# FFN norm weight spread into PSUM by TensorE instead of per-tile SBUF broadcast loads, with the related sync-queue loads and waits removed

A Trainium2 kernel in raw Bass, reviewed for correctness before it was run.

## The reference

~~~python
import math
import jax
import jax.numpy as jnp
from jax import lax
import numpy as np
D_MODEL = 1024
BATCH = 1
SEQ = 1024
DEPTH = 1
DEC_BATCH = 8
DEC_SEQ = 4
PAST_LEN = 4096
PAGE_SIZE = 128
MIX_WIDTH = D_MODEL
ATTN_HEADS = 8
ATTN_KV_HEADS = 2
HEAD_DIM = 64
GQA_GROUP = ATTN_HEADS // ATTN_KV_HEADS
ATTN_WIDTH = ATTN_HEADS * HEAD_DIM
KV_WIDTH = ATTN_KV_HEADS * HEAD_DIM
WINDOW = 128
ATTN_BLOCK = WINDOW
ATTN_SCALE = HEAD_DIM ** -0.5
REL_BUCKETS = 32
REL_MAX_DIST = WINDOW
HG_WIDTH = MIX_WIDTH - ATTN_WIDTH
HG_HEADS = 4
HG_DK = HG_WIDTH // HG_HEADS
HG_DV = HG_WIDTH // HG_HEADS
HG_CHUNK = 64
PEER_HEADS = 8
PEER_NKEYS = 128
PEER_EXPERTS = PEER_NKEYS * PEER_NKEYS
PEER_DKEY = 256
PEER_HALF = PEER_DKEY // 2
PEER_TOPK = 16
PEER_BLOCK = 128
EPS = 1e-6
IN_WIDTH = ATTN_WIDTH + 2 * KV_WIDTH + 4 * HG_WIDTH
SPLITS = [ATTN_WIDTH, ATTN_WIDTH + KV_WIDTH, ATTN_WIDTH + 2 * KV_WIDTH,
          ATTN_WIDTH + 2 * KV_WIDTH + HG_WIDTH, ATTN_WIDTH + 2 * KV_WIDTH + 2 * HG_WIDTH,
          ATTN_WIDTH + 2 * KV_WIDTH + 3 * HG_WIDTH]
F32 = jnp.float32
kernel_name = 'hymba_swa_hgrn2_peer_step'
def rmsnorm(x, w):
    xf = x.astype(F32)
    y = xf * lax.rsqrt(jnp.mean(xf * xf, axis=-1, keepdims=True) + EPS)
    return (y * w.astype(F32)).astype(x.dtype)
def t5_bucket(dist):
    n = jnp.maximum(dist, 0)
    max_exact = REL_BUCKETS // 2
    nf = jnp.maximum(n, 1).astype(F32)
    large = max_exact + (jnp.log(nf / max_exact) / math.log(REL_MAX_DIST / max_exact)
                         * (REL_BUCKETS - max_exact)).astype(jnp.int32)
    large = jnp.minimum(large, REL_BUCKETS - 1)
    return jnp.where(n < max_exact, n, large)
def rel_bias(dist, table):
    q_len, k_len = dist.shape
    b = table.astype(F32)[t5_bucket(dist)]
    return jnp.transpose(b, (2, 0, 1)).reshape(ATTN_KV_HEADS, GQA_GROUP, q_len, k_len)
def sink_softmax(s, mask, sinks):
    sink = sinks.astype(F32).reshape(ATTN_KV_HEADS, GQA_GROUP, 1, 1)
    s = jnp.where(mask, s, -jnp.inf)
    m = jnp.maximum(jnp.max(s, axis=-1, keepdims=True), sink)
    p = jnp.exp(s - m)
    return p / (jnp.sum(p, axis=-1, keepdims=True) + jnp.exp(sink - m))
def swa_prompt(q, k, v, sinks, rel_table):
    bsz, seq = q.shape[:2]
    nb = seq // ATTN_BLOCK
    qb = q.reshape(bsz, nb, ATTN_BLOCK, ATTN_KV_HEADS, GQA_GROUP, HEAD_DIM)
    kb = k.reshape(bsz, nb, ATTN_BLOCK, ATTN_KV_HEADS, HEAD_DIM)
    vb = v.reshape(bsz, nb, ATTN_BLOCK, ATTN_KV_HEADS, HEAD_DIM)
    pad = ((0, 0), (1, 0), (0, 0), (0, 0), (0, 0))
    kk = jnp.concatenate([jnp.pad(kb[:, :-1], pad), kb], axis=2)
    vv = jnp.concatenate([jnp.pad(vb[:, :-1], pad), vb], axis=2)
    s = jnp.einsum('bnqhgd,bnkhd->bnhgqk', qb, kk).astype(F32) * ATTN_SCALE
    dist = (jnp.arange(ATTN_BLOCK)[:, None] + ATTN_BLOCK) - jnp.arange(2 * ATTN_BLOCK)[None, :]
    kpos = jnp.arange(nb)[:, None] * ATTN_BLOCK - ATTN_BLOCK + jnp.arange(2 * ATTN_BLOCK)[None, :]
    mask = ((dist >= 0) & (dist <= WINDOW))[None] & (kpos >= 0)[:, None, :]
    p = sink_softmax(s + rel_bias(dist, rel_table), mask[:, None, None], sinks)
    o = jnp.einsum('bnhgqk,bnkhd->bnqhgd', p, vv.astype(F32))
    return o.reshape(bsz, seq, ATTN_WIDTH)
def swa_sample(q, k, v, k_buf, v_buf, sinks, rel_table):
    bsz, t = q.shape[:2]
    wb = k_buf.shape[1]
    kk = jnp.concatenate([k_buf.astype(k.dtype), k], axis=1)
    vv = jnp.concatenate([v_buf.astype(v.dtype), v], axis=1)
    qg = q.reshape(bsz, t, ATTN_KV_HEADS, GQA_GROUP, HEAD_DIM)
    s = jnp.einsum('bqhgd,bkhd->bhgqk', qg, kk).astype(F32) * ATTN_SCALE
    dist = (wb + jnp.arange(t))[:, None] - jnp.arange(wb + t)[None, :]
    mask = (dist >= 0) & (dist <= WINDOW)
    p = sink_softmax(s + rel_bias(dist, rel_table), mask, sinks)
    o = jnp.einsum('bhgqk,bkhd->bqhgd', p, vv.astype(F32)).reshape(bsz, t, ATTN_WIDTH)
    return o, kk[:, t:], vv[:, t:]
def hgrn2_chunked(q, k, logf, v, s0, chunk):
    bsz, t = q.shape[:2]
    n = t // chunk
    def split(a):
        a = a.reshape(bsz, n, chunk, HG_HEADS, a.shape[-1])
        return jnp.transpose(a, (1, 0, 3, 2, 4))
    idx = jnp.arange(chunk)
    causal = (idx[:, None] >= idx[None, :])[:, :, None]
    def step(state, inp):
        qc, kc, gc, vc = inp
        b = jnp.cumsum(gc, axis=-2)
        dec = jnp.exp(jnp.where(causal, b[:, :, :, None, :] - b[:, :, None, :, :], -jnp.inf))
        a = jnp.einsum('bhtk,bhtsk,bhsk->bhts', qc, dec, kc)
        o = jnp.einsum('bhts,bhsv->bhtv', a, vc) + jnp.einsum('bhtk,bhkv->bhtv', qc * jnp.exp(b), state)
        b_last = b[:, :, -1:, :]
        state = jnp.exp(b_last[:, :, 0, :])[..., None] * state + jnp.einsum(
            'bhsk,bhsv->bhkv', kc * jnp.exp(b_last - b), vc)
        return state, o
    s_new, o = lax.scan(step, s0, (split(q), split(k), split(logf), split(v)))
    o = jnp.transpose(o, (1, 0, 3, 2, 4)).reshape(bsz, t, HG_HEADS, HG_DV)
    return o, s_new
def peer(x2d, w_q, sub_keys, u, v):
    n_tok, d = x2d.shape
    nblk = -(-n_tok // PEER_BLOCK)
    xp = jnp.pad(x2d, ((0, nblk * PEER_BLOCK - n_tok), (0, 0))).reshape(nblk, PEER_BLOCK, d)
    keys = sub_keys.astype(F32)
    def blk(xb):
        qry = (xb @ w_q).astype(F32).reshape(PEER_BLOCK, PEER_HEADS, 2, PEER_HALF)
        sc = jnp.einsum('thcd,hcnd->thcn', qry, keys)
        sv, si = lax.top_k(sc, PEER_TOPK)
        cand = sv[:, :, 0, :, None] + sv[:, :, 1, None, :]
        cidx = si[:, :, 0, :, None] * PEER_NKEYS + si[:, :, 1, None, :]
        fv, fi = lax.top_k(cand.reshape(PEER_BLOCK, PEER_HEADS, PEER_TOPK * PEER_TOPK), PEER_TOPK)
        eidx = jnp.take_along_axis(cidx.reshape(PEER_BLOCK, PEER_HEADS, PEER_TOPK * PEER_TOPK), fi, axis=-1)
        gate = jax.nn.softmax(fv, axis=-1)
        ue = u[eidx]
        ve = v[eidx]
        act = jax.nn.gelu(jnp.einsum('thkd,td->thk', ue, xb).astype(F32), approximate=False)
        return jnp.einsum('thk,thkd->td', (gate * act).astype(xb.dtype), ve)
    y = lax.map(blk, xp).reshape(nblk * PEER_BLOCK, d)
    return y[:n_tok]
def decoder_layer(x, cache, lb, norm_mix_w, w_in, sinks, rel_table, hg_norm_w, w_o,
                  norm_ffn_w, peer_w_q, peer_sub_keys, peer_u, peer_v):
    bsz, t, _ = x.shape
    xn = rmsnorm(x, norm_mix_w)
    proj = xn @ w_in
    q_a, k_a, v_a, q_h, f_h, i_h, g_h = jnp.split(proj, SPLITS, axis=-1)
    q_a = q_a.reshape(bsz, t, ATTN_HEADS, HEAD_DIM)
    k_a = k_a.reshape(bsz, t, ATTN_KV_HEADS, HEAD_DIM)
    v_a = v_a.reshape(bsz, t, ATTN_KV_HEADS, HEAD_DIM)
    if cache is None:
        attn = swa_prompt(q_a, k_a, v_a, sinks, rel_table)
        wb = min(WINDOW, t)
        k_new, v_new = k_a[:, t - wb:], v_a[:, t - wb:]
        s0 = jnp.zeros((bsz, HG_HEADS, HG_DK, HG_DV), F32)
    else:
        k_buf, v_buf, s_prev = cache
        attn, k_new, v_new = swa_sample(q_a, k_a, v_a, k_buf, v_buf, sinks, rel_table)
        s0 = s_prev.astype(F32)
    fgate = lb + (1.0 - lb) * jax.nn.sigmoid(f_h.astype(F32))
    heads = lambda a: a.reshape(bsz, t, HG_HEADS, -1)
    o_h, s_new = hgrn2_chunked(heads(jax.nn.silu(q_h.astype(F32))), heads(1.0 - fgate),
                               heads(jnp.log(fgate)), heads(i_h.astype(F32)), s0,
                               math.gcd(t, HG_CHUNK))
    o_h = o_h * lax.rsqrt(jnp.mean(o_h * o_h, axis=-1, keepdims=True) + EPS)
    o_h = o_h.reshape(bsz, t, HG_WIDTH) * hg_norm_w.astype(F32) * jax.nn.silu(g_h.astype(F32))
    mix = jnp.concatenate([attn.astype(x.dtype), o_h.astype(x.dtype)], axis=-1) @ w_o
    h = x + mix
    hn = rmsnorm(h, norm_ffn_w)
    y = h + peer(hn.reshape(bsz * t, D_MODEL), peer_w_q, peer_sub_keys, peer_u, peer_v).reshape(bsz, t, D_MODEL)
    return y, k_new.astype(x.dtype), v_new.astype(x.dtype), s_new.astype(x.dtype)
def setup_inputs(seed: int = 0) -> dict:
    key = jax.random.key(seed)
    ks = jax.random.split(key, 18)
    def nrm(k, shape, scale):
        return jax.random.normal(k, shape, F32) * scale
    win_buf = min(WINDOW, PAST_LEN)
    return {
        'x_prompt': nrm(ks[0], (BATCH, SEQ, D_MODEL), 1.0),
        'x_sample': nrm(ks[1], (DEC_BATCH, DEC_SEQ, D_MODEL), 1.0),
        'cache_k_win': nrm(ks[2], (DEPTH, DEC_BATCH, win_buf, ATTN_KV_HEADS, HEAD_DIM), 1.0),
        'cache_v_win': nrm(ks[3], (DEPTH, DEC_BATCH, win_buf, ATTN_KV_HEADS, HEAD_DIM), 1.0),
        'state_hgrn': nrm(ks[4], (DEPTH, DEC_BATCH, HG_HEADS, HG_DK, HG_DV), 0.5),
        'norm_mix_w': 1.0 + nrm(ks[5], (DEPTH, D_MODEL), 0.02),
        'w_in': nrm(ks[6], (DEPTH, D_MODEL, IN_WIDTH), D_MODEL ** -0.5),
        'attn_sinks': nrm(ks[7], (DEPTH, ATTN_HEADS), 0.5),
        'rel_bias_table': nrm(ks[8], (REL_BUCKETS, ATTN_HEADS), 0.5),
        'hg_lb': nrm(ks[9], (DEPTH + 1, HG_WIDTH), 0.1),
        'hg_norm_w': 1.0 + nrm(ks[10], (DEPTH, HG_WIDTH), 0.02),
        'w_o': nrm(ks[11], (DEPTH, MIX_WIDTH, D_MODEL), MIX_WIDTH ** -0.5),
        'norm_ffn_w': 1.0 + nrm(ks[12], (DEPTH, D_MODEL), 0.02),
        'peer_w_q': nrm(ks[13], (DEPTH, D_MODEL, PEER_HEADS * PEER_DKEY), D_MODEL ** -0.5),
        'peer_sub_keys': nrm(ks[14], (DEPTH, PEER_HEADS, 2, PEER_NKEYS, PEER_HALF), PEER_HALF ** -0.5),
        'peer_u': nrm(ks[15], (DEPTH, PEER_EXPERTS, D_MODEL), D_MODEL ** -0.5),
        'peer_v': nrm(ks[16], (DEPTH, PEER_EXPERTS, D_MODEL), 0.5),
        'norm_final_w': 1.0 + nrm(ks[17], (D_MODEL,), 0.02),
    }
def reference(x_prompt, x_sample, cache_k_win, cache_v_win, state_hgrn, norm_mix_w, w_in,
              attn_sinks, rel_bias_table, hg_lb, hg_norm_w, w_o, norm_ffn_w, peer_w_q,
              peer_sub_keys, peer_u, peer_v, norm_final_w):
    lower_bounds = jnp.cumsum(jax.nn.softmax(hg_lb.astype(F32), axis=0), axis=0)
    xp, xs = x_prompt, x_sample
    kp_l, vp_l, sp_l, ks_l, vs_l, ss_l = [], [], [], [], [], []
    for l in range(DEPTH):
        weights = (lower_bounds[l], norm_mix_w[l], w_in[l], attn_sinks[l], rel_bias_table, hg_norm_w[l],
                   w_o[l], norm_ffn_w[l], peer_w_q[l], peer_sub_keys[l], peer_u[l], peer_v[l])
        xp, kp, vp, sp = decoder_layer(xp, None, *weights)
        xs, ksm, vsm, ssm = decoder_layer(xs, (cache_k_win[l], cache_v_win[l], state_hgrn[l]), *weights)
        kp_l.append(kp)
        vp_l.append(vp)
        sp_l.append(sp)
        ks_l.append(ksm)
        vs_l.append(vsm)
        ss_l.append(ssm)
    y_prompt = rmsnorm(xp, norm_final_w)
    y_sample = rmsnorm(xs, norm_final_w)
    return (y_prompt, y_sample, jnp.stack(kp_l), jnp.stack(vp_l), jnp.stack(sp_l),
            jnp.stack(ks_l), jnp.stack(vs_l), jnp.stack(ss_l))
_drawn_inputs = setup_inputs
def setup_inputs(seed=0):
    import zlib
    import numpy as np
    out = dict(_drawn_inputs(seed))
    spreads = {}
    factors = {'attn_sinks': 25.521, 'norm_final_w': 8.105}
    for name, (base, spread) in spreads.items():
        noise = np.random.default_rng([zlib.crc32(name.encode()), seed]).standard_normal(out[name].shape)
        drawn = base * np.exp(spread * noise) if base else spread * noise
        out[name] = jnp.asarray(drawn.astype(out[name].dtype))
    for name, factor in factors.items():
        out[name] = (out[name] * factor).astype(out[name].dtype)
    return out
~~~

## The kernel before

This version passed the check below.

Parts that the change does not touch are left out, as marked.

~~~python
from contextlib import ExitStack
import numpy as np
import concourse.bass as bass
from concourse import mybir
F32 = mybir.dt.float32
I32 = mybir.dt.int32
U32 = mybir.dt.uint32
U8 = mybir.dt.uint8
BF16 = mybir.dt.bfloat16
ALU = mybir.AluOpType
ACT = mybir.ActivationFunctionType
AX = mybir.AxisListType
P = 128
D = 1024
DC = D // P
SEQ, DEC_B, DEC_T = 1024, 8, 4
NS = DEC_B * DEC_T
TILES = SEQ // P
TOK = SEQ + NS
HEADS, KV, DH = 8, 2, 64
GRP = HEADS // KV
SCALE = DH ** -0.5
HG = 4
BUCKETS, WINDOW = 32, 128
NEG = -1.0e30
CHUNKS = 22
C_Q, C_K, C_V, C_QH, C_F, C_I, C_G = 0, 4, 5, 6, 10, 14, 18
PH, TOPK = 8, 16
PICKS = PH * TOPK
WIDE, NARROW = 4, 4
FLAT = WIDE * TOPK
CANDS = FLAT + (TOPK - WIDE) * NARROW
LEVELS = [64, 32, 16, 8, 4, 2, 1]
NL = len(LEVELS) + 1
LOWEST = -3.0e38
EPS = 1e-6
RING = 15
U_SETS = {0: (0, 1, 2, 3, 12), 1: (8,), 4: (9, 10)}
V_SETS = {0: (4, 5, 6, 7, 14, 13), 4: (11,)}
V_LAG = 2
DIAGS = 3
ACTS = 16
SUM_LAG = 2
SIDE, SIDE_LAG, GATES_AT_HAND = P, 3, 8
SGRP = P // NS
S_OFF = (C_G + 4 - 1) * NS
S_NEXT = S_OFF + D + NS
# ... lines 48 to 50 left out
LATER = 2 * CHUNKS
BLOCK_AT = {-1: [96 + 2 * b for b in range(10)],
# ... lines 53 to 56 left out
FOLD_AT = [40 + 2 * c for c in range(2 * PH)]
EARLY = {5: (0, 1), 6: (2, 3, 4), 7: (5, 6, 7, 8), 8: (9, 10, 11, 12), 9: (13,), 10: (14, 15), 11: (16, 17), 12: (18,),
         13: (19,), 14: (20, 21, 22), 15: (23, 24), 16: (25, 26), 17: (27, 28, 29), 18: (30, 31), 19: (32, 33), 20: (34,), 21: (35, 36)}
FIRST_LEFT = 37
SKEW = 3 * P
ORDER = [0, 1, 2, 3, 4, TILES, 5, 6, 7]
TURN_AFTER = [1, 3, 5, 7, 9, 11, 13]
BIAS_AFTER = [1, 3]
SKIP_M = 14
STATE_AT = [0, 2, 4, 7, 9, 11, 14, 16]
MIX, TURN, SCALED, SUMMED, SQUARED, NORMED, NORM_TURN, NORM_KEPT = range(1000, 1008)
W_O, SCORE, KEPT, TOP, CAND, PLACES, CAND_TOP, SPLIT, ONE_HOT, GATE, PICK = range(1100, 2200, 100)
def late_times(mix, w_o, summed, score, kept, top, cand, cand_top, split, one_hot, pick):
    t = {MIX: mix, TURN: mix + 1, SCALED: mix + 2, SUMMED: summed, SQUARED: summed + 1, NORM_TURN: summed + 1,
         NORM_KEPT: summed + 2, NORMED: summed + 3, CAND: cand, PLACES: cand + 1, SPLIT: split, GATE: split + 2, PICK: pick}
# ... lines 72 to 78 left out
TIMES_FIRST = {k: k for k in range(59)} | late_times(
    56, lambda c: 59 + c // 2, 67, lambda c: 72 + 3 * c // 4, lambda g: 78 + 6 * g, lambda g, x: 79 + 6 * g + x,
    99, lambda j: 100 + 2 * j, 108, 110, 117)
TIMES_NEAR = {k: k for k in range(28)} | {20: 9, 29: 13, 30: 14} | {k: k - 10 for k in range(32, 56)} | late_times(
    46, lambda c: 49 + c // 2, 58, lambda c: 63 + 3 * c // 4, lambda g: 69 + 6 * g, lambda g, x: 70 + 6 * g + 2 * x,
    92, lambda j: 94 + 3 * j, 106, 107, 114)
TIMES_FAR = {1: -34, 4: -22, 6: -19, 8: -16, 10: -9, 20: -7, 12: -6, 14: -4, 16: -3, 17: -2, 18: -1, 19: 0, 29: 1, 21: 2,
# ... lines 86 to 88 left out
TIMES_SAMPLE = {1: -24, 5: -22, 2: -18, 4: -15, 6: -13, 7: -12, 10: -11, 9: -10, 11: -8, 12: -6, 13: -4, 14: -2, 17: -1, 15: 0,
# ... lines 90 to 137 left out
U_SLOTS = ring_table(U_SETS)
V_SLOTS = ring_table(V_SETS)
# ... lines 140 to 147 left out
def build(nc, a):
    proj = nc.dram_tensor("proj", (TILES, P, CHUNKS, P), F32, kind="Internal").ap()
    skewed = nc.dram_tensor("skewed", (HEADS * P * SKEW,), F32, kind="Internal").ap()
    proj_s = nc.dram_tensor("proj_s", (P, CHUNKS, NS), F32, kind="Internal").ap()
    xn_dram = nc.dram_tensor("xn_dram", (P, DC * PASS3), F32, kind="Internal").ap()
    ctx = ExitStack()
    with ctx:
        def sb(name, shape, dt=F32):
            return ctx.enter_context(nc.sbuf_tensor(name, shape, dt))
        def sem(name):
            return ctx.enter_context(nc.semaphore(name))
# ... lines 159 to 178 left out
        ps = ctx.enter_context(nc.psum_tensor("ps", [P, 8, 512], F32))
        Y = [ps[:, 0, :], ps[:, 1, :]]
        F = [ps[:, 4 + n, :] for n in range(4)]
        hn_u = ps[:, 2:4, :].rearrange("p b x -> p (b x)")
        SCORE_BANK = (2, 3, 0, 1)
# ... lines 184 to 193 left out
        rmax, nmax, den, esink = vec(GRP), vec(HEADS), vec(HEADS), vec(HEADS)
        decay, ssq4 = vec(HG), vec(HG)
        ssq, rstd = vec(1), vec(1)
        ssq_y, rstd_y = vec(1), vec(1)
        gsum, iota16 = vec(PH), vec(TOPK)
        tsel, tab_rep, bsel = vec(DEC_T), vec(HEADS), vec(DEC_B)
        fold = vec(NS)
        staged_s = vec(NS)
        assert taken[0] <= 200
        names = """consts_in w_o_in w_q_in x_a0 x_a1 masks_in masks_kept a_root a_scaled a_turned a_kept w_a0 w_a1 w_a2 w_a3 w_b0 w_b1
            i_turned i_kept g_turned g_kept keys_in m_mm m_kept_a m_kept_v bias_mm bias_kept bias_out bias_in wp_done kept proj_out0 proj_out1 block kept_b proj_out proj_out_odd
            ident_in parked xn_in table_in
            x_in proj_in w_ffn_in w_fin_in kv_shifted turned kept_ig v_kept
            scores s_masked p_ready p_turned p_kept pv mix_attn
            hg_f hg_ln hg_k lev_d lev_e lev_q lev_mm lev_kept
            qe_exp qe_ready kd_d kd_exp kd_ready kd_turned kd_kept hg_out s_new rms_root mix_ready
            mix_turned mix_kept h_mm h_ready ssq_root rstd_ready h_turned h_t_kept hn_taken
            sc_mm sc_kept gate_d gate_exp topk_done
            sc_done y_taken y_root y_ready y_out
            dots diag_ready vsum side_sum gate_moved own_dve own_act rows_written
            caches_in cache_out out_kv k7_turned k7_kept set_up lb_shifted lb_exp s_turned s_tab_ready s_bias_mm s_bias_kept
            st_in0 st_in1 st_in2 st_out0 st_out1 st_out2 kdm_ready st_mm st_new ot_kept ot_turned o_kept""".split()
        S = {n: sem(n) for n in names}
        row_in = [sem(f"row_in{n}") for n in range(RING)]
        ring = rows[:, :].rearrange("p (r d) -> p r d", d=D)
# ... lines 219 to 251 left out
        xn_3 = rows[:, 12 * D - DC * PASS3:12 * D]
        staged_odd = rows[:, 7 * D:7 * D + PASS3]
        staged_s_odd = rows[:, 7 * D + PASS3:7 * D + PASS2]
        wp = [rows[:, (12 + n) * D:(13 + n) * D].rearrange("p (c n) -> p c n", c=DC) for n in range(2)]
        wp_later = [bias[:, n * D:(n + 1) * D].rearrange("p (c n) -> p c n", c=DC) for n in range(2)]
        w_first = wp + [w_o[:, n, :].rearrange("p (c n) -> p c n", c=DC) for n in range(2)]
        xn_first = xn_3_first.rearrange("p (c t) -> p c t", c=DC)
        place_of = {0: (xn_1, 0), 1: (xn_1, P), 2: (xn_2, 0), 3: (xn_2, P), 4: (xn_2, 2 * P), TILES: (xn_2, 3 * P),
                    5: (xn_first, 0), 6: (xn_first, P), 7: (xn_first, 2 * P)}
        table = resid[1][0:BUCKETS + 1, :].rearrange("p (h q) -> p h q", h=HEADS)
        bucket_of = resid[0][0:BUCKETS + 1, 0:SKEW]
        replicated = [r2[:, 0:4 * SKEW], bias[:, 0:4 * SKEW]]
        w_ffn = [rows[:, 14 * D:15 * D] if f == 0 else r3[:, :] for f in range(TILES + 1)]
        w_fin = r2[:, D:2 * D]
        y_squares = [r2[:, D:2 * D] if w < TILES - 1 else r2[:, 0:D] for w in range(TILES + 1)]
        kc_t = bias[:, 0:D]
        vc = bias[:, D:2 * D].rearrange("p (b x) -> p b x", b=DEC_B)
        s_probs = r2[:, 0:D + NS]
        s_probs_t = [r2[:, D + NS + c * P:D + NS + (c + 1) * P] if c < 7 else
                     r1[:, S_NEXT + 652 + (c - 7) * P:S_NEXT + 652 + (c - 6) * P] for c in range(9)]
        s_mask = r1[:, S_OFF:S_NEXT]
        s_bias = r1[:, S_NEXT:S_NEXT + 264].rearrange("p (g j) -> p g j", g=KV)
        s_oh = r1[:, S_NEXT + 264:S_NEXT + 396]
        s_tab = r1[:, S_NEXT + 396:S_NEXT + 652]
        k7_out, k_s_out = staged[:, 0:P], staged[0:NS, P:2 * P]
# ... lines 277 to 289 left out
        def _(sp):
# ... lines 291 to 301 left out
            token_tile(0)
            sp.dma_start(ident[:, :], a["ident"]).then_inc(S["ident_in"], 16)
            sp.dma_start(w_mix, a["norm_mix_t"]).then_inc(S["ident_in"], 16)
            token_tile(1)
            sp.dma_start(masks, a["level_masks"]).then_inc(S["masks_in"], 16)
            for dst, src in ((mix_scale[:, 4:8], "hg_norm_t"), (lb_in, "hg_lb_t"), (sinks, "sinks"), (sinks_s, "sinks_s"),
                             (iota16, "iota16"), (tsel, "tsel"), (tab_rep, "table_rep"), (bsel, "bsel"), (fold, "fold")):
                sp.dma_start(dst, a[src]).then_inc(S["consts_in"], 16)
            sp.dma_start(w_ffn_t, a["norm_ffn"][0, :].rearrange("(c p) -> p c", p=P), allow_slow_non_contiguous=True).then_inc(S["consts_in"], 16)
            sp.dma_start(table[0:BUCKETS, :, :], a["table"]).then_inc(S["table_in"], 16)
            sp.dma_start(bucket_of, a["bucket_of"]).then_inc(S["table_in"], 16)
# ... lines 313 to 322 left out
            for part in (6, 7):
                cs = slice(2 * part, 2 * part + 2)
                sp.dma_start(w_sc[:, cs, :], w_q_t[:, cs, :]).then_inc(S["w_q_in"], 16)
            sp.wait_ge(S["a_kept"], 2 * (TILES + 1))
            sp.dma_start(xn_dram, xn_3_first).then_inc(S["parked"], 16)
            sp.wait_ge(S["masks_kept"], 1)
            sp.wait_ge(S["wp_done"], CHUNKS)
            sp.dma_start(w_o[:, :, :], a["w_o"].rearrange("(c p) n -> p c n", p=P)).then_inc(S["w_o_in"], 16)
            def finish(w):
                if w < TILES - 1:
                    sp.wait_ge(S["y_root"], w + 1)
                    sp.dma_start(w_fin, a["norm_final"]).then_inc(S["w_fin_in"], 16)
                sp.wait_ge(S["y_ready"], w + 1)
                sp.dma_start(a["y_sample"] if is_sample(w) else y_tiles[w], resid[w % 2][0:ntok(w), :]).then_inc(S["y_out"], 16)
            def load_w_ffn(f):
                sp.wait_ge(S["topk_done"], f + 1)
                sp.dma_start(w_ffn[f], a["norm_ffn"]).then_inc(S["w_ffn_in"], 16)
            def load_proj(f):
                sp.wait_ge(S["sc_done"], f)
                if f == 1:
                    for j in range(2):
                        sp.wait_ge(S[f"proj_out{j}"], 16 * (CHUNKS // 2))
                if f == 2:
                    sp.wait_ge(S["proj_out_odd"], stores_before(CHUNKS, True))
                    sp.wait_ge(S["proj_out"], stores_before(CHUNKS))
                if f == 5:
                    sp.wait_ge(S["proj_out"], stores_before(LATER))
                sp.dma_start(pj, proj[f, :, 0:CHUNKS - 1, :]).then_inc(S["proj_in"], 16)
                if f == 2:
                    load_w_ffn(f - 1)
                sp.wait_ge(S["kv_shifted"], f + 1)
                sp.dma_start(k_t[:, 1, :], proj[f, :, CHUNKS - 1, :]).then_inc(S["proj_in"], 16)
                if f >= 2 and f - 2 in BLOCK_AT:
                    sp.wait_ge(S["block"], blocks_before(f - 1, 0))
                    load_bias()
            def load_sample(f):
                sp.wait_ge(S["sc_done"], f)
                sp.wait_ge(S["s_new"], f)
                sp.dma_start(spj, proj_s[:, 0:CHUNKS - 1, :]).then_inc(S["proj_in"], 16)
                sp.dma_start(s_mask, a["s_mask"]).then_inc(S["caches_in"], 16)
                sp.dma_start(s_oh, a["s_onehot"]).then_inc(S["caches_in"], 16)
                sp.dma_start(a["v_win_prompt"], v_n[:, 1, :]).then_inc(S["out_kv"], 16)
                sp.dma_start(a["state_prompt"], state[:, :, :]).then_inc(S["out_kv"], 16)
                sp.wait_ge(S["k7_kept"], 1)
                sp.dma_start(k_t[:, 1, 0:NS], proj_s[:, CHUNKS - 1, :]).then_inc(S["proj_in"], 16)
                sp.dma_start(a["k_win_prompt"], k7_out).then_inc(S["out_kv"], 16)
            def load_caches():
# ... lines 370 to 374 left out
            def sample_caches(f):
                sp.wait_ge(S["v_kept"], f + 2)
                for b in range(DEC_B):
                    sp.dma_start(a["k_win_sample"][b, WINDOW - DEC_T:WINDOW, :],
# ... lines 379 to 398 left out
            for p in periods:
# ... lines 400 to 404 left out
                sample = f is not None and is_sample(f)
                if sample:
                    sample_caches(f)
                if w is not None:
                    finish(w)
                    if sample:
                        sample_state(2)
                    sp.wait_ge(S["y_out"], 16 * w + 16)
                if f is not None:
                    if f == 0:
                        sp.wait_ge(S["bias_mm"], 2)
                    sp.dma_start(resid[f % 2][0:ntok(f), :], a["x_sample"] if sample else x_tiles[f]).then_inc(S["x_in"], 16)
                    if f == 0:
                        sp.dma_start(w_ffn[f], a["norm_ffn"]).then_inc(S["w_ffn_in"], 16)
                    if f == TILES - 1:
                        sp.wait_ge(S["h_ready"], f + 1)
                        load_caches()
                    if sample:
                        sample_states()
                    elif is_sample(f + 1):
                        load_sample(f + 1)
                    else:
                        load_proj(f + 1)
                    if f >= 2:
                        load_w_ffn(f)
                    if sample:
                        sp.dma_start(w_fin, a["norm_final"]).then_inc(S["w_fin_in"], 16)
            sp.wait_ge(S["y_out"], 16 * (TILES + 1))
            sp.wait_ge(S["out_kv"], 16 * (3 + 2 * DEC_B))
            sp.wait_ge(S["cache_out"], 32)
        @block.gpsimd
        def _(pool):
            def store_1(c, j):
                nc.gpsimd.dma_start(proj[1, :, place(c), :], staged_1[j]).then_inc(S[f"proj_out{j}"], 16)
            def gather_u(g, k):
                slot, earlier, use = U_SLOTS[PICKS * g + k]
                if use == 1 and slot in (12, 13):
                    pool.wait_ge(S["block"], len(BLOCK_AT[-1]))
                if earlier is not None:
                    pool.wait_ge(S["dots"], earlier + 1)
                nc.gpsimd.indirect_dma_start(
                    ring[:, slot, :], None, a["peer_u"],
                    bass.IndirectOffsetOnAxis(ap=idx[g % 2][:, k:k + 1], axis=0), engine_sem=S["rows_written"])\
                    .then_inc(row_in[slot], 16)
            def gather_v(g, k):
                slot, earlier, use = V_SLOTS[PICKS * g + k]
                if use == 1 and slot in (12, 13):
                    pool.wait_ge(S["block"], len(BLOCK_AT[-1]))
                if use == 1 and slot == 14:
                    pool.wait_ge(S["hn_taken"], 1)
                if use == 1 and slot == 7:
                    pool.wait_ge(S["proj_out_odd"], stores_before(len(BLOCK_AT[-1]), True))
                if earlier is not None:
                    pool.wait_ge(S["vsum"], earlier + 1)
                    if earlier < PICKS:
                        pool.wait_ge(S["side_sum"], earlier + 1)
                nc.gpsimd.indirect_dma_start(
                    ring[:, slot, :], None, a["peer_v"],
                    bass.IndirectOffsetOnAxis(ap=idx[g % 2][:, k:k + 1], axis=0), engine_sem=S["rows_written"])\
                    .then_inc(row_in[slot], 16)
            for n in range(4):
                nc.gpsimd.dma_start(w_first[n], a["w_in"][n]).then_inc(S[f"w_a{n}"], 16)
            for c in range(CHUNKS):
                nxt = c + 4 if c + 4 < CHUNKS else c - (CHUNKS - 2) if c >= CHUNKS - 2 else None
                pool.wait_ge(S["wp_done"], c + 1)
                if nxt is not None:
                    nc.gpsimd.dma_start(w_first[c % 4 if c < CHUNKS - 2 else c % 2], a["w_in"][nxt])\
                        .then_inc(S[f"w_a{c % 4 if c < CHUNKS - 2 else c % 2}"], 16)
                pool.wait_ge(S["kept"], c + 1)
                store_1(c, c % 2)
            for j in range(2):
                pool.wait_ge(S[f"proj_out{j}"], 16 * (CHUNKS // 2))
            pool.wait_ge(S["parked"], 16)
            for g in range(TILES + 1):
                pool.wait_ge(S["topk_done"], g + 1)
                if g == 1:
                    pool.wait_ge(S["block"], CHUNKS)
                if g == 4:
                    pool.wait_ge(S["block"], LATER)
                for k in range(steps_of(g) + V_LAG):
                    if k < steps_of(g):
# ... lines 486 to 489 left out
        def _(act):
# ... lines 491 to 509 left out
            def keep_first(c):
# ... lines 511 to 513 left out
                if c >= 2:
                    act.wait_ge(S[f"proj_out{j}"], 16 * (c // 2))
                nc.scalar.activation(staged_1[j], ps[:, 2 + j, P:2 * P], ACT.Copy).then_inc(S["kept"], 1)
            def keep_fold(c):
                act.wait_ge(S["m_mm"], c + 1)
# ... lines 519 to 555 left out
            def front(k, f):
                first = f == 0
                n = NS if is_sample(f) else P
                if not is_sample(f):
                    if k == 1 and not first:
                        act.wait_ge(S["pv"], 2 * f)
                        nc.scalar.activation(v_n[:, 0, :], v_n[:, 1, :], ACT.Copy)
                        nc.scalar.activation(k_t[:, 0, :], k_t[:, 1, :], ACT.Copy).then_inc(S["kv_shifted"], 1)
                    if k == 1 and first:
                        nc.scalar.activation(k_t[:, 0, 0:1], eps, ACT.Copy).then_inc(S["kv_shifted"], 1)
                    if k == 6 and first:
                        act.wait_ge(S["turned"], 1)
                        nc.scalar.activation(v_n[:, 1, :], F[2][:, 0:P], ACT.Copy).then_inc(S["v_kept"], 1)
                    if k == 20 and first:
                        act.wait_ge(S["kept"], C_F + 4)
                        nc.scalar.activation(slots(C_QH, 4), slots(C_QH, 4), ACT.Silu)
                        nc.scalar.activation(slots(C_F, 4), slots(C_F, 4), ACT.Sigmoid).then_inc(S["kept_ig"], 1)
                    if k == 32 and first:
                        act.wait_ge(S["i_turned"], 1)
# ... lines 575 to 578 left out
                    if k == 6 and not first:
                        act.wait_ge(S["turned"], f + 1)
                        act.wait_ge(S["proj_in"], 32 * f)
                        nc.scalar.activation(slots(C_I, 4), F[0].rearrange("p (c t) -> p c t", c=4), ACT.Copy)
                        nc.scalar.activation(slots(C_G, 4), F[1].rearrange("p (c t) -> p c t", c=4), ACT.Silu)
                        nc.scalar.activation(v_n[:, 1, :], F[2][:, 0:P], ACT.Copy).then_inc(S["v_kept"], 1)
                        nc.scalar.activation(slots(C_QH, 4), slots(C_QH, 4), ACT.Silu)
                        nc.scalar.activation(slots(C_F, 4), slots(C_F, 4), ACT.Sigmoid).then_inc(S["kept_ig"], 1)
                    for kv in range(KV):
                        if k == 12 + 7 * kv:
# ... lines 589 to 595 left out
                    if k == 29:
                        act.wait_ge(S["hg_f"], f + 1)
                        if f:
                            act.wait_ge(S["hn_taken"], f)
                        nc.scalar.activation(cum.rearrange("p (c t) -> p c t", c=4), slots(C_F, 4), ACT.Ln)\
                          .then_inc(S["hg_ln"], 1)
# ... lines 602 to 633 left out
                for g in range(4):
                    if k == KEPT + g and not is_sample(f):
                        act.wait_ge(S["sc_mm"], 4 * f + g + 1)
                        act.wait_ge(S["rstd_ready"], f + 1)
                        nc.scalar.activation(sc[:, 4 * g:4 * g + 4, :], F[SCORE_BANK[g]].rearrange("p (c t) -> p c t", c=4),
                                             ACT.Copy, scale=rstd).then_inc(S["sc_kept"], 1)
                if k == KEPT and is_sample(f):
                    act.wait_ge(S["sc_mm"], 4 * f + 4)
                    act.wait_ge(S["rstd_ready"], f + 1)
                    nc.scalar.activation(sc[:, 0:4, :], F[SCORE_BANK[0]].rearrange("p (c t) -> p c t", c=4),
                                         ACT.Copy, scale=rstd).then_inc(S["sc_kept"], 1)
                if k == GATE:
                    nh = heads_of(f)
# ... lines 647 to 649 left out
            def sample_front(k, f):
# ... lines 651 to 655 left out
                if k == 6:
                    act.wait_ge(S["turned"], f + 1)
                    act.wait_ge(S["out_kv"], 16 * 3)
                    nc.scalar.activation(v_n[0:NS, 1, :], F[2][0:NS, 0:P], ACT.Copy).then_inc(S["v_kept"], 1)
                    nc.scalar.activation(k_s_out, F[2][0:NS, P:2 * P], ACT.Copy).then_inc(S["v_kept"], 1)
                if k == 9:
                    act.wait_ge(S["s_bias_mm"], 1)
# ... lines 663 to 765 left out
        def _(pe):
# ... lines 767 to 835 left out
            def front(k, f):
# ... lines 837 to 841 left out
                else:
# ... lines 843 to 857 left out
                    if k == 4 and not first:
# ... lines 859 to 862 left out
                        for c in range(4):
                            nc.tensor.transpose(F[1][:, P * c:P * (c + 1)], slots(C_G + c, 1)[:, 0, :], ident[:, :])
                        nc.tensor.transpose(F[2][:, 0:P], slots(C_V, 1)[:, 0, :], ident[:, :]).then_inc(S["turned"], 1)
                    for kv in range(KV):
                        part = slice(DH * kv, DH * (kv + 1))
                        base = 2 if kv == 0 else 0
                        if k == 8 + 4 * kv:
                            pe.wait_ge(*((S["v_kept"], 1) if first else (S["kept_ig"], f + 1)))
                            pe.wait_ge(S["kv_shifted"], f + 1)
                            for j in range(GRP):
                                last = nc.tensor.matmul(F[base + j // 2][:, 256 * (j % 2) + P * lo:256 * (j % 2) + 256],
# ... lines 874 to 883 left out
                        if k == 18 + 7 * kv:
                            pe.wait_ge(S["p_kept"], 2 * f + kv + 1)
                            pe.wait_ge(S["v_kept"], f + 1)
                            for j in range(GRP):
                                h = GRP * kv + j
# ... lines 889 to 940 left out
                if k == NORM_TURN:
                    pe.wait_ge(S["h_ready"], f + 1)
                    turn(F[0], resid[f % 2][:, 0:512], 4, n)
                    turn(F[1], resid[f % 2][:, 512:1024], 4, n).then_inc(S["h_turned"], 1)
                if SCORE <= k < SCORE + 4 * DC:
                    g, d = divmod(k - SCORE, DC)
# ... lines 947 to 956 left out
            def sample_front(k, f):
                m_step = k + SKIP_M
                if k == 1:
                    pe.wait_ge(S["sc_kept"], 4 * f)
                    nc.tensor.transpose(F[3][:, 0:P], k_t[:, 1, :], ident[:, :]).then_inc(S["k7_turned"], 1)
                if k == 4:
                    pe.wait_ge(S["proj_in"], 32 * f)
                    nc.tensor.transpose(F[2][0:NS, 0:P], slots(C_V, 1, spj)[:, 0, :], ident[:, :])
                    nc.tensor.transpose(F[2][0:NS, P:2 * P], k_t[:, 1, 0:NS], ident[:, :]).then_inc(S["turned"], 1)
                if k == 7:
                    pe.wait_ge(S["s_tab_ready"], 2)
# ... lines 968 to 973 left out
                for kv in range(KV):
                    part = slice(DH * kv, DH * (kv + 1))
                    if k == 10 + 7 * kv:
                        if kv == 0:
                            pe.wait_ge(S["v_kept"], f + 2)
                        else:
                            pe.wait_ge(S["p_kept"], 2 * f + 1)
# ... lines 981 to 1011 left out
                for l in range(3):
                    if m_step == 50 + 2 * l:
# ... lines 1014 to 1018 left out
                        if l == 0:
                            pe.wait_ge(S["kept_ig"], f + 1)
                        else:
                            pe.wait_ge(S["lev_kept"], NL * f + l)
# ... lines 1023 to 1058 left out
            def add_row(g, k):
                n = PICKS * g + k
                m = ntok(g)
                if k == 0 and g:
                    pe.wait_ge(S["y_taken"], g)
                if k == 0 and g == 0:
                    pe.wait_ge(S["kept_b"], len(BLOCK_AT[-1]))
                pe.wait_ge(S["diag_ready"], n + 1)
                slot, _, use = V_SLOTS[n]
                pe.wait_ge(row_in[slot], 16 * use)
                for j in range(2):
                    lo = SIDE if g == 0 and j == 0 else 0
                    last = nc.tensor.matmul(Y[j][0:m, lo:512], diag[:, n % DIAGS, 0:m], ring[:, slot, 512 * j + lo:512 * (j + 1)],
                                            start=(k == 0), stop=(k == steps_of(g) - 1))
                last.then_inc(S["vsum"], 1)
            for i in range(2):
                turn_tile(i)
            for c in range(CHUNKS):
                project(c)
                if c in TURN_AFTER:
                    turn_tile(2 + TURN_AFTER.index(c))
                if c in BIAS_AFTER:
                    spread_bias(BIAS_AFTER.index(c))
                for k in EARLY.get(c, ()):
                    front(k, 0)
            for p in periods:
                w, g, f = parts(p)
                for k in [*steps(p), *range(PICKS, PICKS + SUM_LAG)]:
                    if g is not None and 0 <= k - SUM_LAG < steps_of(g):
                        add_row(g, k - SUM_LAG)
                    if k < PICKS:
                        for label, tile in front_at(p, k):
                            front(label, tile)
                    if p == -1 and k in FOLD_AT:
                        fold_keys(FOLD_AT.index(k))
                    if block_at(p, k) is not None:
                        project_later(p, k, block_at(p, k))
        @block.vector
        def _(dve):
            own = Own(dve, S["own_dve"])
            mark, settle = own.mark, own.settle
            V = nc.vector
# ... lines 1101 to 1125 left out
            V.tensor_copy(level_masks[:, :, :], masks.rearrange("p (l t) -> p l t", l=NL)).then_inc(S["masks_kept"], 1)
            dve.wait_ge(S["consts_in"], 16 * 10)
            lb_e = lb_in.rearrange("p (r h) -> p r h", r=2)
            mark(V.tensor_tensor(lb, lb_e[:, 0, :], lb_e[:, 1, :], ALU.max))
# ... lines 1130 to 1177 left out
            def front(k, f):
# ... lines 1179 to 1183 left out
                else:
                    q_s, k_s = slots(C_QH, 4).rearrange(flat), slots(C_F, 4).rearrange(flat)
                    for kv in range(KV):
                        if k == 10 + 7 * kv:
                            if f == 2 and kv == 0:
                                dve.wait_ge(S["diag_ready"], PICKS + GATES_AT_HAND)
                            mask_scores(f, kv, lo)
                    if k == 20:
                        dve.wait_ge(S["kept_ig"], f + 1)
                        for h in range(HG):
                            last = V.tensor_scalar(slots(C_F, 4)[:, h, :], slots(C_F, 4)[:, h, :], oml[:, h:h + 1],
                                                   lb[:, h:h + 1], ALU.mult, ALU.add)
                        last.then_inc(S["hg_f"], 1)
                    if k == 27:
# ... lines 1198 to 1203 left out
                        V.tensor_tensor(mix[:, 0:512].rearrange("p (h d) -> p h d", h=HEADS),
                                        F[2].rearrange("p (h d) -> p h d", h=HEADS),
                                        den.unsqueeze(2).to_broadcast([P, HEADS, DH]), ALU.mult).then_inc(S["mix_attn"], 1)
                    if k == 30:
                        dve.wait_ge(S["hg_ln"], f + 1)
# ... lines 1209 to 1235 left out
                    if k == 47:
                        dve.wait_ge(S["lev_mm"], NL * f + 6)
                        c3 = cum.rearrange("p (c t) -> p c t", c=4)
                        V.tensor_tensor(lev[1].rearrange("p (c t) -> p c t", c=4),
                                        c3[:, :, P - 1:P].to_broadcast([P, HG, P]), c3, ALU.subtract).then_inc(S["kd_d"], 1)
                    if k == 49:
                        dve.wait_ge(S["kd_exp"], f + 1)
# ... lines 1243 to 1268 left out
                if k == SUMMED:
                    dve.wait_ge(S["h_mm"], 2 * f + 2)
                    dve.wait_ge(S["x_in"], 16 * f + 16)
                    for j in range(2):
                        cols = slice(512 * j, 512 * (j + 1))
# ... lines 1274 to 1284 left out
                if k == NORMED:
# ... lines 1286 to 1292 left out
                    else:
                        V.reciprocal(rstd, rstd).then_inc(S["rstd_ready"], 1)
                nh = heads_of(f)
                picks = TOPK * nh
# ... lines 1297 to 1349 left out
                if k == PICK:
# ... lines 1351 to 1358 left out
                    V.tensor_tensor(gate_out[f][:, 0:picks].rearrange("p (h k) -> p h k", h=nh), fv[:, 0:nh],
                                    gsum[:, 0:nh].unsqueeze(2).to_broadcast([P, nh, TOPK]), ALU.mult).then_inc(S["topk_done"], 1)
                    dve.wait_ge(S["topk_done"], f + 1)
            def top16(values, best, places):
                for x, b in zip(values, best):
# ... lines 1364 to 1374 left out
            def sample_front(k, f):
# ... lines 1376 to 1415 left out
                if m_step == 43:
                    dve.wait_ge(S["kept_ig"], f + 1)
                    for h in range(HG):
                        last = V.tensor_scalar(slots(C_F, 4, spj)[:, h, :], slots(C_F, 4, spj)[:, h, :], oml[:, h:h + 1],
# ... lines 1420 to 1475 left out
            def dot(g, k):
                n = PICKS * g + k
                slot, _, use = U_SLOTS[n]
                dve.wait_ge(row_in[slot], 16 * use)
                if n >= ACTS:
                    dve.wait_ge(S["diag_ready"], n - ACTS + 1)
                col = act_g[:, n % ACTS:n % ACTS + 1]
                V.tensor_tensor_reduce(ring[:, slot, :], ring[:, slot, :], hn_u, 1.0, 0.0, ALU.mult, ALU.add, col).then_inc(S["dots"], 1)
            def side(k):
                slot, _, use = V_SLOTS[k]
                dve.wait_ge(S["diag_ready"], k + 1)
                dve.wait_ge(row_in[slot], 16 * use)
                col = act_g[:, k % ACTS:k % ACTS + 1]
                part = ring[:, slot, 0:SIDE]
# ... lines 1490 to 1494 left out
            def finish(k, w):
# ... lines 1496 to 1500 left out
                if k == taken:
                    dve.wait_ge(S["vsum"], PICKS * w + steps_of(w))
                    if w == 0:
                        dve.wait_ge(S["side_sum"], PICKS)
                        V.tensor_tensor(resid[0][:, 0:SIDE], side_acc, resid[0][:, 0:SIDE], ALU.add)
                    for j in range(2):
# ... lines 1507 to 1510 left out
                if k == scaled:
                    dve.wait_ge(S["y_root"], w + 1)
                    dve.wait_ge(S["w_fin_in"], 16 * min(w + 1, TILES))
                    mark(V.reciprocal(rstd_y[0:m, :], rstd_y[0:m, :]))
                    settle()
# ... lines 1516 to 1522 left out
            for p in periods:
# ... lines 1524 to 1529 left out
                    if w == 0 and k < SIDE_LAG:
                        side(PICKS + k - SIDE_LAG)
                    if w is not None:
                        finish(k, w)
                    for label, tile in front_at(p, k):
                        front(label, tile)
                    if p == -1 and k - 1 in FOLD_AT:
                        keep_fold(FOLD_AT.index(k - 1))
                if f is not None:
                    if g is not None:
                        dve.wait_ge(S["dots"], PICKS * (g + 1))
                    dve.wait_ge(S["rstd_ready"], f + 1)
                    dve.wait_ge(S["w_ffn_in"], 16 * f + 16)
                    if is_sample(f):
                        for r in range(SGRP):
                            mark(V.scalar_tensor_tensor(hn_u[NS * r:NS * (r + 1), :], resid[f % 2][0:NS, :], rstd[0:NS, :],
                                                        w_ffn[f][0:NS, :], ALU.mult, ALU.mult))
                        settle()
                    else:
                        V.scalar_tensor_tensor(hn_u, resid[f % 2][:, :], rstd, w_ffn[f], ALU.mult, ALU.mult)\
                            .then_inc(S["hn_taken"], 1)
                        dve.wait_ge(S["hn_taken"], f + 1)
def bucket(dist):
    exact = BUCKETS // 2
    n = np.maximum(dist, 0)
    nf = np.maximum(n, 1).astype(np.float32)
    step = np.log(nf / np.float32(exact)) / np.float32(np.log(WINDOW / exact)) * np.float32(BUCKETS - exact)
    return np.where(n < exact, n, np.minimum(exact + step.astype(np.int32), BUCKETS - 1))
def constants():
    dist = 2 * P - 1 - np.arange(SKEW)
    valid = (dist >= 0) & (dist <= WINDOW)
    bucket_of = np.zeros((BUCKETS + 1, SKEW), np.float32)
# ... lines 1562 to 1574 left out
    return {
# ... lines 1576 to 1578 left out
        "iota16": np.tile(np.arange(TOPK, dtype=np.float32), (P, 1)),
# ... lines 1580 to 1583 left out
        "s_mask": np.tile(np.where(flat, 0.0, NEG).astype(np.float32), (GRP, 1)),
    }
def layout(i):
# ... lines 1587 to 1591 left out
    return {
# ... lines 1593 to 1603 left out
        "norm_ffn": np.tile(i["norm_ffn_w"], (P, 1)),
        "norm_final": np.tile(i["norm_final_w"], (P, 1)),
        "sinks": np.tile(sinks, (P, 1)),
        "sinks_s": np.repeat(sinks.reshape(KV, GRP).T, NS, axis=0),
        "table": np.repeat(i["rel_bias_table"][:, :, None], P, axis=2),
        "table_rep": np.tile(i["rel_bias_table"], (DEC_T, 1)),
# ... lines 1610 to 1614 left out
OUTS = {"y_prompt": (SEQ, D), "y_sample": (NS, D), "k_win_prompt": (WINDOW, P), "v_win_prompt": (WINDOW, P),
        "state_prompt": (P, HG, P), "k_win_sample": (DEC_B, WINDOW, P), "v_win_sample": (DEC_B, WINDOW, P),
        "state_out": (DEC_B, P, HG * P)}
def kernel(**inputs):
# ... lines 1619 to 1623 left out
    for name, array in (layout(given) | constants()).items():
        array = np.ascontiguousarray(array)
        arrays[f"in_{name}"] = array
        aps[name] = nc.dram_tensor(f"in_{name}", array.shape, mybir.dt.from_np(array.dtype), kind="ExternalInput").ap()
    for name, shape in OUTS.items():
        aps[name] = nc.dram_tensor(f"out_{name}", shape, F32, kind="ExternalOutput").ap()
# ... lines 1630 to 1639 left out
~~~

## The change

The FFN norm weight was loaded as a 128-row broadcast from DRAM for every token tile, into ring slot 14 or the scratch `r3`. The change builds that broadcast on TensorE. Eight small matmuls multiply a broadcast column of `w_ffn_t` by the identity, leaving the weight row on every partition of `hn_u`, and VectorE then forms the normalised activations in place. This removes nine 512 KiB DMAs, the `w_ffn_in` semaphore, and the wait that kept the first gather into slot 14 behind the norm.

~~~diff
--- before.py
+++ after.py
@@ -202,9 +202,9 @@
         assert taken[0] <= 200
         names = """consts_in w_o_in w_q_in x_a0 x_a1 masks_in masks_kept a_root a_scaled a_turned a_kept w_a0 w_a1 w_a2 w_a3 w_b0 w_b1
             i_turned i_kept g_turned g_kept keys_in m_mm m_kept_a m_kept_v bias_mm bias_kept bias_out bias_in wp_done kept proj_out0 proj_out1 block kept_b proj_out proj_out_odd
             ident_in parked xn_in table_in
-            x_in proj_in w_ffn_in w_fin_in kv_shifted turned kept_ig v_kept
+            x_in proj_in w_spread w_fin_in kv_shifted turned kept_ig v_kept
             scores s_masked p_ready p_turned p_kept pv mix_attn
             hg_f hg_ln hg_k lev_d lev_e lev_q lev_mm lev_kept
             qe_exp qe_ready kd_d kd_exp kd_ready kd_turned kd_kept hg_out s_new rms_root mix_ready
             mix_turned mix_kept h_mm h_ready ssq_root rstd_ready h_turned h_t_kept hn_taken
@@ -260,9 +260,8 @@
                     5: (xn_first, 0), 6: (xn_first, P), 7: (xn_first, 2 * P)}
         table = resid[1][0:BUCKETS + 1, :].rearrange("p (h q) -> p h q", h=HEADS)
         bucket_of = resid[0][0:BUCKETS + 1, 0:SKEW]
         replicated = [r2[:, 0:4 * SKEW], bias[:, 0:4 * SKEW]]
-        w_ffn = [rows[:, 14 * D:15 * D] if f == 0 else r3[:, :] for f in range(TILES + 1)]
         w_fin = r2[:, D:2 * D]
         y_squares = [r2[:, D:2 * D] if w < TILES - 1 else r2[:, 0:D] for w in range(TILES + 1)]
         kc_t = bias[:, 0:D]
         vc = bias[:, D:2 * D].rearrange("p (b x) -> p b x", b=DEC_B)
@@ -333,11 +332,8 @@
                     sp.wait_ge(S["y_root"], w + 1)
                     sp.dma_start(w_fin, a["norm_final"]).then_inc(S["w_fin_in"], 16)
                 sp.wait_ge(S["y_ready"], w + 1)
                 sp.dma_start(a["y_sample"] if is_sample(w) else y_tiles[w], resid[w % 2][0:ntok(w), :]).then_inc(S["y_out"], 16)
-            def load_w_ffn(f):
-                sp.wait_ge(S["topk_done"], f + 1)
-                sp.dma_start(w_ffn[f], a["norm_ffn"]).then_inc(S["w_ffn_in"], 16)
             def load_proj(f):
                 sp.wait_ge(S["sc_done"], f)
                 if f == 1:
                     for j in range(2):
@@ -347,10 +343,8 @@
                     sp.wait_ge(S["proj_out"], stores_before(CHUNKS))
                 if f == 5:
                     sp.wait_ge(S["proj_out"], stores_before(LATER))
                 sp.dma_start(pj, proj[f, :, 0:CHUNKS - 1, :]).then_inc(S["proj_in"], 16)
-                if f == 2:
-                    load_w_ffn(f - 1)
                 sp.wait_ge(S["kv_shifted"], f + 1)
                 sp.dma_start(k_t[:, 1, :], proj[f, :, CHUNKS - 1, :]).then_inc(S["proj_in"], 16)
                 if f >= 2 and f - 2 in BLOCK_AT:
                     sp.wait_ge(S["block"], blocks_before(f - 1, 0))
@@ -413,10 +407,8 @@
                 if f is not None:
                     if f == 0:
                         sp.wait_ge(S["bias_mm"], 2)
                     sp.dma_start(resid[f % 2][0:ntok(f), :], a["x_sample"] if sample else x_tiles[f]).then_inc(S["x_in"], 16)
-                    if f == 0:
-                        sp.dma_start(w_ffn[f], a["norm_ffn"]).then_inc(S["w_ffn_in"], 16)
                     if f == TILES - 1:
                         sp.wait_ge(S["h_ready"], f + 1)
                         load_caches()
                     if sample:
@@ -424,10 +416,8 @@
                     elif is_sample(f + 1):
                         load_sample(f + 1)
                     else:
                         load_proj(f + 1)
-                    if f >= 2:
-                        load_w_ffn(f)
                     if sample:
                         sp.dma_start(w_fin, a["norm_final"]).then_inc(S["w_fin_in"], 16)
             sp.wait_ge(S["y_out"], 16 * (TILES + 1))
             sp.wait_ge(S["out_kv"], 16 * (3 + 2 * DEC_B))
@@ -449,10 +439,8 @@
             def gather_v(g, k):
                 slot, earlier, use = V_SLOTS[PICKS * g + k]
                 if use == 1 and slot in (12, 13):
                     pool.wait_ge(S["block"], len(BLOCK_AT[-1]))
-                if use == 1 and slot == 14:
-                    pool.wait_ge(S["hn_taken"], 1)
                 if use == 1 and slot == 7:
                     pool.wait_ge(S["proj_out_odd"], stores_before(len(BLOCK_AT[-1]), True))
                 if earlier is not None:
                     pool.wait_ge(S["vsum"], earlier + 1)
@@ -1070,8 +1058,18 @@
                     lo = SIDE if g == 0 and j == 0 else 0
                     last = nc.tensor.matmul(Y[j][0:m, lo:512], diag[:, n % DIAGS, 0:m], ring[:, slot, 512 * j + lo:512 * (j + 1)],
                                             start=(k == 0), stop=(k == steps_of(g) - 1))
                 last.then_inc(S["vsum"], 1)
+            def spread_norm(g, f):
+                if g is None:
+                    pe.wait_ge(S["kept"], CHUNKS)
+                    pe.wait_ge(S["consts_in"], 16 * 10)
+                else:
+                    pe.wait_ge(S["dots"], PICKS * (g + 1))
+                for c in range(DC):
+                    last = nc.tensor.matmul(hn_u[:, P * c:P * (c + 1)], w_ffn_t[:, c:c + 1].to_broadcast([P, P]), ident[:, :],
+                                            start=True, stop=True)
+                last.then_inc(S["w_spread"], 1)
             for i in range(2):
                 turn_tile(i)
             for c in range(CHUNKS):
                 project(c)
@@ -1083,8 +1081,10 @@
                     front(k, 0)
             for p in periods:
                 w, g, f = parts(p)
                 for k in [*steps(p), *range(PICKS, PICKS + SUM_LAG)]:
+                    if f is not None and k == (PICKS if f else BLOCK_AT[-1][0]):
+                        spread_norm(g, f)
                     if g is not None and 0 <= k - SUM_LAG < steps_of(g):
                         add_row(g, k - SUM_LAG)
                     if k < PICKS:
                         for label, tile in front_at(p, k):
@@ -1538,16 +1538,16 @@
                 if f is not None:
                     if g is not None:
                         dve.wait_ge(S["dots"], PICKS * (g + 1))
                     dve.wait_ge(S["rstd_ready"], f + 1)
-                    dve.wait_ge(S["w_ffn_in"], 16 * f + 16)
+                    dve.wait_ge(S["w_spread"], f + 1)
                     if is_sample(f):
-                        for r in range(SGRP):
+                        for r in reversed(range(SGRP)):
                             mark(V.scalar_tensor_tensor(hn_u[NS * r:NS * (r + 1), :], resid[f % 2][0:NS, :], rstd[0:NS, :],
-                                                        w_ffn[f][0:NS, :], ALU.mult, ALU.mult))
+                                                        hn_u[0:NS, :], ALU.mult, ALU.mult))
                         settle()
                     else:
-                        V.scalar_tensor_tensor(hn_u, resid[f % 2][:, :], rstd, w_ffn[f], ALU.mult, ALU.mult)\
+                        V.scalar_tensor_tensor(hn_u, resid[f % 2][:, :], rstd, hn_u, ALU.mult, ALU.mult)\
                             .then_inc(S["hn_taken"], 1)
                         dve.wait_ge(S["hn_taken"], f + 1)
 def bucket(dist):
     exact = BUCKETS // 2
~~~

## The check

The check is the build for the chip, then a run in the instruction-level simulator with its race detector on. The run must end, and the outputs must be finite and agree with the reference within bounds. The ways it can end:

A. it passes
B. a data race: two accesses to the same memory (SBUF, PSUM or DRAM) that nothing orders, a PSUM bank conflict among them
C. a semaphore race: a wait that different increments can meet, or an increment or clear that is not ordered with a wait and can change what the wait sees
D. deadlock or hang: instructions wait on each other for ever, whether the build finds the cycle, the simulator stops, or the run times out
E. NaN or inf turns up in an output or on the way
F. wrong values: finite, but they differ from the reference by more than the check allows
G. a read of memory that was never written or still holds another tile's data, or an access out of bounds
H. the build refuses the kernel: no space, an operand or instruction that the hardware rules do not allow, or a check of the builder such as low-precision accumulation
I. the chip stops the program with an error

## The review, before the run

**Values.** `w_ffn_t` holds `norm_ffn[c*128+p]` at [p, c]. With a broadcast column as stationary operand and `ident` as moving operand, `out[m, 128c+n] = w[128c+n]`. This is the old tiled row, and the sum has one nonzero term. Each matmul is 128 columns, four to a bank, each with `start=True, stop=True`. Nothing accumulates, so clearing the bank's written bits is harmless.

**Operands.** `scalar_tensor_tensor(hn_u, resid, rstd, hn_u)` has one PSUM tensor input. The Trainium skill's PSUM page allows VectorE at most one. The output was already fp32 in banks 2–3. The zero-step stationary operand is new among the visible lines, which leaves a small builder risk.

**Sample replication.** `reversed(range(SGRP))` writes partitions 96, 64 and 32 first, and partition 0 last and in place. The base is therefore read before it is overwritten. This relies on VectorE order for a write after a read, with only a closing `settle()`. That is probably accepted.

**Banks 2–3, f = 0.**
- The spread runs at k = 96. `kept >= CHUNKS` covers ScalarE's reads of `ps[:, 2 + j, ...]`.
- Folds end at k = 70. Score steps end at 72 + 93//4 = 95 and must already have waited for all folded keys.
- Blocks starting at 96 appear to use `Y`, since `add_row` waits for `kept_b`.

**Banks 2–3, f ≥ 1.** `dots >= PICKS*(g+1)` covers the last reader of the old `hn_u`. DVE then waits for `w_spread >= f+1`. There is one increment per f, nine in all.

**Deadlock.** At k = 128 TensorE waits for dot 127 before adding rows 126 and 127.
- Dot 127 needs `diag_ready >= 112`.
- Its gather follows V row 124, whose six-slot ring needs `vsum >= 119`. Row 118 was issued at k = 120.
- No cycle.

**`consts_in`.** Nine loop loads plus `w_ffn_t` make 10, and the wait is for 160. Safe.

**Slot 14.** Its `hn_taken` wait protected only `w_ffn[0]`, which is gone. Pool already waits for `topk_done`, `parked`, `proj_out0` and `proj_out1`.

**`w_fin` counts.** Seven loads in `finish` plus the sample load make 8. DVE asks for `16*min(w+1, TILES)`. The count is right.

**Least trusted place: the sync queue in the sample period (f = 8, w = 6).** The deleted `load_w_ffn` was not only a DMA. It held `sp.wait_ge(S["topk_done"], f + 1)`. The old tail was `load_w_ffn(8)`, which waited for `topk_done >= 9`, followed by `sp.dma_start(w_fin, a["norm_final"])`. The second load therefore inherited the wait. The new tail goes from `sample_states()` straight to the `w_fin` load.

`w_fin` is `r2[:, D:2*D]`, which is shared scratch. `s_probs` reaches `D+NS`, seven `s_probs_t` blocks lie in that half, and `y_squares[6]` is exactly that half.

- `y_ready >= 7` in `finish(6)` orders the previous `w_fin` reader.
- The attention buffers must be finished before `y_squares[6]`.
- No visible line orders this load after the rest of the sample front: mixing, the turned `h`, squares, scores, candidates and one-hots. All of that ends only at `topk_done = 9`.
- `sample_states()` can at best prove that the recurrence is over, and more than half the front follows it.

If any later scratch lies in the upper half of `r2`, the DMA write is unordered against a VectorE, ScalarE or TensorE access. The allocation is tight: `r1` holds projections and sample tables, and `r3` was held until `topk_done`. Such reuse is likely. The sample's two-head layout might use only the low half, which is the main route to passing.

The same removed wait sat at the end of every period with f ≥ 2, so the early state loads of period 7 may have leaned on it too. The other visible loads keep their own guards (`sc_done`, `kv_shifted`, `y_root`, `block`, `h_ready`).

Chances: A 0.34, B 0.48, C 0.02, D 0.03, E 0.01, F 0.05, G 0.02, H 0.04, I 0.01.

Forecast: B

## The result

The version failed with a data race.

~~~text
RaceCondition: Single-core race (core 0)
WRITE(r2) without proper synchronization with prior op WRITE(r2) that updates w_fin_in to 128, but this WRITE only waited on w_fin_in >= 112. The prior op is SDMA packets on HWDGE queue of SP (qSPDynamicHW) engines 0,1,2,3,4,5,6,7,8,9,10,11,12,13,14,15 (#156 on engine 0).
Prior Instruction I-288 :  SP DMACopy wait:S[st_out1]>=48 out=[dt.float32@r2_set+1024:[[2048, 128], [1, 1024]]] in=[dt.float32@in_norm_final_set:[[1024, 128], [1, 1024]]] queue=qSPDynamicHW mode=Copy oob_is_err=True cce_op=AluOpType.bypass single_packet=False ant_dge_precooked=True  update:S[w_fin_in]+=16
Current Instruction I-31304 : DVE TensorTensor wait:S[st_out2]>=32 out=[dt.float32@r2_set+1024:[[2048, 128], [128, 4], [1, 32]]] in=[dt.float32@ps_set+2048:[[4096, 128], [1, 128]], dt.float32@small_set+10:[[200, 128], [1, 4], [0, 32]]] op=AluOpType.mult 
~~~

## The repair

A later version passed the same check. Against the failing version:

~~~diff
--- before.py
+++ after.py
@@ -412,18 +412,19 @@
                         sp.wait_ge(S["h_ready"], f + 1)
                         load_caches()
                     if sample:
                         sample_states()
                     elif is_sample(f + 1):
                         load_sample(f + 1)
                     else:
                         load_proj(f + 1)
                     if sample:
+                        sp.wait_ge(S["topk_done"], f + 1)
                         sp.dma_start(w_fin, a["norm_final"]).then_inc(S["w_fin_in"], 16)
             sp.wait_ge(S["y_out"], 16 * (TILES + 1))
             sp.wait_ge(S["out_kv"], 16 * (3 + 2 * DEC_B))
             sp.wait_ge(S["cache_out"], 32)
         @block.gpsimd
         def _(pool):
             def store_1(c, j):
                 nc.gpsimd.dma_start(proj[1, :, place(c), :], staged_1[j]).then_inc(S[f"proj_out{j}"], 16)
             def gather_u(g, k):
~~~

## Why

The fault lies in a wait that was deleted along with the DMA it preceded. Before the change, the sync queue ended the sample period (f = 8) with `load_w_ffn(f)` and then `sp.dma_start(w_fin, a["norm_final"])`. The helper opened with `sp.wait_ge(S["topk_done"], f + 1)`. Because the queue runs in program order, the `w_fin` load also waited for `topk_done >= 9`. After the change nothing visible stands between `sample_states()` and that load.

The destination is shared scratch: `w_fin = r2[:, D:2 * D]`. The message fits this step by step.

- **The prior write.** `finish` issues seven loads (w = 0 to 6), which bring `w_fin_in` to 112. The sample-period load is the eighth and brings it to 128. That is I-288, the DMA that "updates w_fin_in to 128", writing 1024 columns from `r2` offset 1024. Its only printed wait is `S[st_out1]>=48`, on a state-output semaphore, which fits its place straight after `sample_states()`.
- **The current write.** I-31304 is a VectorE `TensorTensor` multiply. It reads `ps` at 2048, which is bank 4 or `F[0]`, and writes four blocks of 32 columns, 128 apart, from the same `r2` offset. The width 32 equals `NS`, so it belongs to the sample tile.
- **What VectorE knew.** It had waited on `w_fin_in >= 112`. The line `dve.wait_ge(S["w_fin_in"], 16 * min(w + 1, TILES))` gives 112 at w = 6. It first asks for 128 at w = 7, later in its program.

So the load can be issued while the sample front is still using the upper half of `r2` as scratch. Neither side waits for the other.

The old order held because VectorE raises `topk_done` at label `PICK`, the end of the tile's front. By then its scratch writes were behind it.

The repair is one line, `sp.wait_ge(S["topk_done"], f + 1)`, inside `if sample:` before the load. At f = 8 it asks for 9, the same value as before. This is a cure: it puts the DMA after the sample front, and VectorE's `finish` at w = 7 still waits for 128 before reading `w_fin`. It adds no cycle, since that version passed.

Nothing else changed. The matmul spread, the in-place multiply with its reversed sample loop, the dropped slot-14 wait and the other deleted `load_w_ffn` calls all stand in the passing version. They have nothing to do with the failure, and the other deleted `topk_done` waits were not needed for this check.

Three things are not settled. The label of I-31304 lies in lines left out, as do the readers of what it writes. The tool names one pair of accesses, so other sample scratch in the same half may also have been exposed.

## On a chip

Yes, it could do harm: the Trainium skill's architecture overview calls unsynchronised concurrent access to the same memory a real hazard, because engines run independently unless a semaphore orders them. If VectorE writes last, columns 0–31, 128–159, 256–287 and 384–415 of the final norm weight are overwritten, and the code issues no further `w_fin` load before w = 7 and w = 8 use it. If the DMA lands between the VectorE write and a use of that scratch, the sample tile would be damaged instead; that consumer is in lines left out, and no chip run is shown.

## The review in hindsight

The review was right in letter and in place. The deciding step was to treat the deleted helper as a wait as well as a load: "The deleted `load_w_ffn` was not only a DMA. It held `sp.wait_ge(S["topk_done"], f + 1)`." It then asked which later statement had been relying on that wait, found the `w_fin` load that followed it, and tied its destination to shared scratch in `r2`.

Its remark that `sample_states()` "can at best prove that the recurrence is over" agrees with the only wait printed on the DMA, `S[st_out1]>=48`.

It left open whether any later scratch used the upper half of `r2`. The line that writes there is among those left out, so this was a fair condition.

It could have added one step. Its "`w_fin` counts" paragraph checked only that readers wait for enough. The same arithmetic shows that no printed VectorE wait asks for more than 112 during the sample front, so no printed `w_fin_in` wait could put the eighth load before its scratch writes; only a wait on the sync queue could order the two the other way. Its side suspicion about the early state loads of period 7 was not borne out: the passing version restores no wait there.

## What to carry to other kernels

When a DMA is deleted together with its wait, list every later instruction in that queue and ask which of them was ordered only by that wait. For each one, check what other data shares its destination buffer and which engine may still be reading or writing it. A semaphore count that is right for the readers of a load says nothing about earlier users of the same bytes; those on the compute engines need an edge in the other direction, before the load is issued.
